# A change to a kernel

A Trainium2 kernel in Tile. Each change is traced through the code before it is run; then its result is given, and at the end why.

## The inputs

From the reference program:

~~~python
D_MODEL = 2048
BATCH = 1
SEQ = 256
DEPTH = 1
D_MIX = D_MODEL
HEAD_DIM = 128
ATT_HEADS = (D_MIX // 2) // HEAD_DIM
D_ATT = ATT_HEADS * HEAD_DIM
D_RNN = D_MIX - D_ATT
RNN_BLOCKS = 8
RNN_BLOCK = D_RNN // RNN_BLOCKS
CONV_WIDTH = 4
LRU_C = 8.0
Q_BLOCK = 128
COL_Q = 0
COL_K = COL_Q + D_ATT
COL_V = COL_K + D_ATT
COL_F = COL_V + D_ATT
COL_RX = COL_F + ATT_HEADS
COL_RG = COL_RX + D_RNN
D_IN_PROJ = COL_RG + D_RNN
N_GROUPS = 4
EXPERTS_PER_GROUP = 8
N_EXPERTS = N_GROUPS * EXPERTS_PER_GROUP
TOP_K_INNER = 2
D_EXPERT = D_MODEL // 8
D_PLE = 256
FORGET_BIAS_INIT = 2.0
EPS = 1e-6
kernel_name = "hymba_fox_rglru_hmoe_layer"
_drawn_inputs = setup_inputs
def setup_inputs(seed: int = 0) -> dict:
    key = jax.random.key(seed)
    ks = jax.random.split(key, 32)
    f32 = jnp.float32
    def nrm(k, shape, scale):
        return jax.random.normal(k, shape, f32) * scale
    def gain(k, shape):
        return 1.0 + 0.02 * jax.random.normal(k, shape, f32)
    u = jax.random.uniform(ks[12], (DEPTH, D_RNN), f32, 0.9, 0.999)
    s_lam = u ** (1.0 / LRU_C)
    lru_lambda = jnp.log(s_lam) - jnp.log1p(-s_lam)
    return {
        "x": nrm(ks[0], (BATCH, SEQ, D_MODEL), 1.0),
        "p": nrm(ks[1], (DEPTH, BATCH, SEQ, D_PLE), 1.0),
        "mix_norm": gain(ks[2], (DEPTH, D_MODEL)),
        "w_in": nrm(ks[3], (DEPTH, D_MODEL, D_IN_PROJ), D_MODEL ** -0.5),
        "b_forget": FORGET_BIAS_INIT + 0.1 * jax.random.normal(ks[4], (DEPTH, ATT_HEADS), f32),
        "q_norm": gain(ks[5], (DEPTH, HEAD_DIM)),
        "k_norm": gain(ks[6], (DEPTH, HEAD_DIM)),
        "conv_w": nrm(ks[7], (DEPTH, CONV_WIDTH, D_RNN), CONV_WIDTH ** -0.5),
        "conv_b": nrm(ks[8], (DEPTH, D_RNN), 0.02),
        "w_rec_gate": nrm(ks[9], (DEPTH, RNN_BLOCKS, RNN_BLOCK, RNN_BLOCK), RNN_BLOCK ** -0.5),
        "b_rec_gate": nrm(ks[10], (DEPTH, D_RNN), 0.02),
        "w_in_gate": nrm(ks[11], (DEPTH, RNN_BLOCKS, RNN_BLOCK, RNN_BLOCK), RNN_BLOCK ** -0.5),
        "b_in_gate": nrm(ks[13], (DEPTH, D_RNN), 0.02),
        "lru_lambda": lru_lambda,
        "w_out": nrm(ks[14], (DEPTH, D_MIX, D_MODEL), D_MIX ** -0.5),
        "ffn_norm": gain(ks[15], (DEPTH, D_MODEL)),
        "w_router_group": nrm(ks[16], (DEPTH, D_MODEL, N_GROUPS), D_MODEL ** -0.5),
        "w_router_expert": nrm(ks[17], (DEPTH, D_MODEL, N_EXPERTS), D_MODEL ** -0.5),
        "w_expert_gate": nrm(ks[18], (DEPTH, N_EXPERTS, D_MODEL, D_EXPERT), D_MODEL ** -0.5),
        "w_expert_up": nrm(ks[19], (DEPTH, N_EXPERTS, D_MODEL, D_EXPERT), D_MODEL ** -0.5),
        "w_expert_down": nrm(ks[20], (DEPTH, N_EXPERTS, D_EXPERT, D_MODEL), D_EXPERT ** -0.5),
        "ple_norm": gain(ks[21], (DEPTH, D_MODEL)),
        "w_ple_gate": nrm(ks[22], (DEPTH, D_MODEL, D_MODEL), D_MODEL ** -0.5),
        "w_ple_up": nrm(ks[23], (DEPTH, D_PLE, D_MODEL), D_PLE ** -0.5),
    }
def setup_inputs(seed=0):
    import zlib
    import numpy as np
    out = dict(_drawn_inputs(seed))
    spreads = {}
    factors = {'mix_norm': 3.762,
     'q_norm': 6.427,
     'k_norm': 6.849,
     'b_rec_gate': 8.0,
     'b_in_gate': 8.0,
     'ffn_norm': 2.916,
     'ple_norm': 8.0}
    for name, (base, spread) in spreads.items():
        noise = np.random.default_rng([zlib.crc32(name.encode()), seed]).standard_normal(out[name].shape)
        drawn = base * np.exp(spread * noise) if base else spread * noise
        out[name] = __import__('jax').numpy.asarray(drawn.astype(out[name].dtype))
    for name, factor in factors.items():
        out[name] = (out[name] * factor).astype(out[name].dtype)
    return out
~~~

## The kernel

This version passes the check below. Parts that the changes do not touch are left out, as marked.

~~~python
from collections import deque
from contextlib import ExitStack
import concourse.bass as bass
import concourse.tile as tile
from concourse import bass_utils, mybir
from concourse.bass import ds, ts
from concourse.masks import make_identity
from concourse._compat import with_exitstack
F32 = mybir.dt.float32
F32R = mybir.dt.float32r
BF16 = mybir.dt.bfloat16
I32 = mybir.dt.int32
U32 = mybir.dt.uint32
AF = mybir.ActivationFunctionType
ALU = mybir.AluOpType
AX = mybir.AxisListType
PSUM = bass.MemoryType.PSUM
P = 128
S = 256
D = 2048
KT = D // P
NH = 8
DH = 128
NE = 32
CAP = 64
# ... lines 26 to 31 left out
LIGHT = 32
HEAVY = 4
ROUNDS = tuple((128 * r, 64, (2 * r, 2 * r + 1)) for r in range(HEAVY // 2)) + tuple(
    (64 * HEAVY + 32 * (j - HEAVY), LIGHT, tuple(range(j, j + 4))) for j in range(HEAVY, NE, 4))
SLOTS = 128 * len(ROUNDS)
BLOCKS = ((0, 512), (512, 512), (1024, 512), (1536, 256), (1792, 256))
FIXED = 4
STAGE1 = tuple((CAP, (j, j + 1)) for j in range(0, FIXED + HEAVY, 2)) + tuple(
# ... lines 40 to 55 left out
def hymba_layer_kernel(ctx, tc, x, xT, gains, w_in, w_f, rnn_v, w_gates, qk_g, b_f, w_out,
# ... lines 57 to 63 left out
    tps = psum1.enter_context(tc.tile_pool(name="tps", bufs=4, space=PSUM))
    slots = deque([ring] * RING)
    def slot():
        pool = slots.popleft()
        slots.append(pool)
        return pool.tile([P, 2048], F32, tag="w", name="wchunk")
# ... lines 70 to 73 left out
    def bank(pool, tag):
        return pool.tile([P, 512], F32, tag=tag, name=tag)
# ... lines 76 to 84 left out
    order = ExitStack()
    order.enter_context(tc.manual_schedule(engines={mybir.EngineType.SP}))
# ... lines 87 to 92 left out
    wk = w1.enter_context(tc.tile_pool(name="wk", bufs=1, side="right"))
# ... lines 94 to 111 left out
    def X(kt):
# ... lines 113 to 123 left out
    for _ in range(WARM):
# ... lines 125 to 138 left out
        for tb in range(2):
            nc.sync.dma_start(h[:, tb, :], x[tb * P:(tb + 1) * P, :])
        ss = wk.tile([P, 2], F32, name="ss")
        for tb in range(2):
# ... lines 143 to 145 left out
        ps = bank(tps, "t")
        for tb in range(2):
# ... lines 148 to 158 left out
    def proj_chT(nb, mid=None):
        ps = [bank(acc, "acc") for _ in range(2)]
        for kc in range(4):
# ... lines 162 to 170 left out
            for j in range(4):
# ... lines 172 to 174 left out
                for blk in range(4):
                    o = ps[blk // 2][:, (blk % 2) * S:(blk % 2 + 1) * S]
                    cs = slice(blk * P, (blk + 1) * P)
                    first = kt == 0 and blk % 2 == 0
                    last = kt == KT - 1 and blk % 2 == 1
# ... lines 180 to 184 left out
        ps = [bank(acc, "acc") for _ in range(2)]
# ... lines 186 to 274 left out
    def forget():
# ... lines 276 to 285 left out
        ps = bank(tps, "t")
        for kt in range(KT):
# ... lines 288 to 294 left out
        ps = bank(tps, "t")
# ... lines 296 to 312 left out
        pt = bank(tps, "t")
        for tb in range(2):
# ... lines 315 to 317 left out
    def normed(ps, nm):
        ss = wk.tile([P, 2, 4], F32, tag="qss", name="qss", bufs=2)
        for tb in range(2):
# ... lines 321 to 324 left out
        sc = wk.tile([P, 2, 4], F32, tag="qsc", name="qsc", bufs=2)
# ... lines 326 to 336 left out
        for tb in range(2):
# ... lines 338 to 342 left out
        for tb in range(2):
            nc.tensor.transpose(qk[:, tb * P:(tb + 1) * P], qn[:, tb, :], ident)
        for tb in range(2):
# ... lines 346 to 392 left out
    half = []
    for g in range(2):
# ... lines 395 to 397 left out
        half.append((qn, kn, v))
# ... lines 399 to 402 left out
    def w_out_steps(nh, ps, steps):
        for st in steps:
            w = chunk(w_out[nh, st])
            for j in range(2):
                k = korder[2 * st + j]
                for n in range(2):
                    uh, ul = split_unit(w[:, (2 * j + n) * 512:(2 * j + n + 1) * 512])
                    for tb in range(2):
                        o = ps[2 * tb + n]
                        c = slice(tb * P, (tb + 1) * P)
# ... lines 413 to 416 left out
        for n in range(2):
            for tb in range(2):
                hs = h[:, tb, (2 * nh + n) * 512:(2 * nh + n + 1) * 512]
                nc.vector.tensor_tensor(hs, hs, ps[2 * tb + n], ALU.add)
    xstack.close()
# ... lines 422 to 428 stand in the diff
    dest = const2.tile([P, 2, 2, 2], F32, name="dest")
    ids = const2.tile([P, NE], I32, name="ids")
    starts = const2.tile([P, NE], I32, name="starts")
    wr = const2.tile([P, 2, 2, 2], F32, name="wr")
    scat8 = const2.tile([P, S], F32R, name="scat8")
    sort_t = tri.rearrange("p (a e) -> p a e", a=4)
    cap_t = rnnv.rearrange("p a b -> p (a b)").rearrange("p (a e) -> p a e", a=2)
    overn = const2.tile([P, 1], I32, name="overn")
    off = const2.tile([P, NE], F32, name="off")
    iota = const2.tile([P, P], F32, name="iota")
    pos01 = const2.tile([P, 2, 2], F32, name="pos01")
    ring2 = ctx.enter_context(tc.tile_pool(name="ring2", bufs=RING2, reuse_waits="tile"))
    slots.extend([ring2] * RING2)
    ps0 = [bank(acc, "acc") for _ in range(4)]
    qn, kn, v = half[1]
    for hd in range(4, 8):
        attention(hd, qn[hd - 4], kn[hd - 4], v)
    w1.close()
    r3 = ExitStack()
    ring3 = r3.enter_context(tc.tile_pool(name="ring3", bufs=RING3, reuse_waits="tile"))
    slots.extend([ring3] * RING3)
    rt = phase1.enter_context(tc.tile_pool(name="rt", bufs=1, side="right", reuse_waits="tile"))
    wrt = rt.tile([P, KT, 36], F32, name="wrt")
# ... lines 452 to 457 stand in the diff
    nc.gpsimd.memset(lower, 1.0)
    nc.gpsimd.affine_select(lower, lower, [[1, P]], ALU.is_gt, 0.0, base=0, channel_multiplier=-1)
    ones_bf = rt.tile([P, P], BF16, name="ones_bf")
    nc.gpsimd.memset(ones_bf, 1.0)
    fold = rt.tile([P, 36], F32, name="fold")
    nc.vector.tensor_tensor(fold, ident[:, 0:36], ident[:, 64:100], ALU.add)
    lgs = rt.tile([P, S], F32, name="lgs")
    nc.gpsimd.memset(lgs, 0.0)
    ss2 = rt.tile([P, 2, 4], F32, name="ss2")
    w_out_steps(0, ps0, range(8))
    w_out_evac(0, ps0)
    def router_chunk(n, lg):
        hT = rt.tile([P, 4, S], F32, tag="hT", name="hT", bufs=2)
        for a in range(2):
# ... lines 472 to 476 left out
            for b in range(2):
                kt = 4 * n + 2 * a + b
                g = gain_sb[:, 1, kt:kt + 1]
                if b == 0:
                    nc.scalar.activation(hT[:, 2 * a + b, :], ps[:, b * S:(b + 1) * S], AF.Copy, scale=g)
# ... lines 482 to 487 left out
        for tb in range(2):
            jk = rt.tile([P, 512], BF16, tag="rjk", name="rjk", bufs=2)
# ... lines 490 to 502 left out
        for tb in range(2):
# ... lines 504 to 519 left out
    hsplit = []
    def split_h(n):
        for tb in range(2):
            a = prep.tile([P, 512], F32R, tag="uh", name="hh")
            b = prep.tile([P, 512], F32R, tag="ul", name="hl")
            hs = h[:, tb, n * 512:(n + 1) * 512]
            nc.scalar.activation(a, hs, AF.Copy)
            nc.gpsimd.tensor_tensor(b, hs, a.bitcast(F32), ALU.subtract)
            hsplit.append((a, b))
# ... lines 529 to 536 left out
        ps = bank(acc, "acc")
        for _ in range(cnt):
            nc.tensor.matmul(ps[:, :P], ident, src, start=True, stop=True)
    lt = bank(tps, "t")
    for tb in range(2):
# ... lines 542 to 547 left out
    asg = const2.tile([P, 2, NE], BF16, name="asg")
    mg = const2.tile([P, 2, 8], F32, name="mg")
    me = const2.tile([P, 2, 8], F32, name="me")
    ig = rt.tile([P, 2, 8], U32, name="ig")
    ie = rt.tile([P, 2, 8], U32, name="ie")
    fi = const2.tile([P, 1], F32, name="fi")
    gm = const2.tile([P, 2, NE], F32, name="gm")
    gn = const2.tile([P, 2, NE], F32, name="gn")
    wt = const2.tile([P, 2, 8], F32, name="wt")
    ltv = lt[:, :72].rearrange("p (t e) -> p t e", t=2)
    nc.vector.tensor_copy(g8[:, :, 0:4], ltv[:, :, 0:4])
    for tb in range(2):
        nc.vector.max(mg[:, tb, :], g8[:, tb, :])
        nc.vector.max_index(ig[:, tb, :], mg[:, tb, :], g8[:, tb, :])
    grpb = grp.rearrange("p a b -> p (a b)")[:, None, :].to_broadcast([P, 2, NE])
    nc.vector.tensor_tensor(gm, grpb, ig[:, :, 0:1].to_broadcast([P, 2, NE]), ALU.not_equal)
    nc.vector.scalar_tensor_tensor(e32, gm, -NEG, ltv[:, :, 4:36], ALU.mult, ALU.add)
    for tb in range(2):
        nc.vector.max(me[:, tb, :], e32[:, tb, :])
        nc.vector.max_index(ie[:, tb, :], me[:, tb, :], e32[:, tb, :])
    nc.vector.tensor_tensor(oh, iota[:, None, None, :NE].to_broadcast([P, 2, 2, NE]),
                            ie[:, :, 0:2, None].to_broadcast([P, 2, 2, NE]), ALU.is_equal)
    nc.vector.tensor_tensor(asg, oh[:, :, 0, :], oh[:, :, 1, :], ALU.add)
    rk = bank(tps, "t")
    cn = bank(tps, "t")
    nc.tensor.matmul(rk[:, :NE], lower, asg[:, 0, :], start=True, stop=True)
    nc.tensor.matmul(rk[:, NE:2 * NE], lower, asg[:, 1, :], start=True, stop=False)
    nc.tensor.matmul(rk[:, NE:2 * NE], ones_bf, asg[:, 0, :], start=False, stop=True)
    nc.tensor.matmul(cn[:, :NE], ones_bf, asg[:, 0, :], start=True, stop=False)
    nc.tensor.matmul(cn[:, :NE], ones_bf, asg[:, 1, :], start=False, stop=True)
    keep_warm(oh.rearrange("p a b e -> p (a b e)"), 15)
    pos = rt.tile([P, 2, NE], F32, name="pos")
    fit, past = grp.rearrange("p a b -> p (a b)"), e32
    rkv = rk[:, :2 * NE].rearrange("p (t e) -> p t e", t=2)
    nc.vector.tensor_scalar(fit, cn[:, :NE], float(CAP), None, ALU.min)
    nc.vector.tensor_tensor_scan(row0, ones[:, :NE], fit, 0.0, ALU.mult, ALU.add)
    nc.vector.tensor_scalar(past, rkv, float(CAP), 4000.0, ALU.is_ge, ALU.mult)
    nc.vector.tensor_tensor(off, row0, fit, ALU.subtract)
    nc.vector.tensor_tensor(past, past, rkv, ALU.add)
    nc.vector.tensor_tensor(pos, past, off[:, None, :].to_broadcast([P, 2, NE]), ALU.add)
# ... lines 588 to 621 stand in the diff
        for tb in range(2):
            nc.vector.tensor_scalar(gm[:, tb, :], oh[:, tb, 0, :], wt[:, tb, 3:4], None, ALU.mult)
            nc.vector.scalar_tensor_tensor(gm[:, tb, :], oh[:, tb, 1, :], wt[:, tb, 4:5], gm[:, tb, :], ALU.mult, ALU.add)
# ... lines 625 to 637 stand in the diff
            nc.vector.tensor_tensor(gn, rks, cap[:, None, :].to_broadcast(two), ALU.is_ge)
            nc.vector.scalar_tensor_tensor(gn, gn, 4000.0, rks, ALU.mult, ALU.add)
            nc.vector.tensor_tensor(gn, gn, start[:, None, :].to_broadcast(two), ALU.add)
            for tb in range(2):
                nc.vector.tensor_tensor(ohd, oh[:, tb, :, :], gn[:, tb:tb + 1, :].to_broadcast(two), ALU.mult)
# ... lines 643 to 654 stand in the diff
        nc.vector.tensor_scalar(base1, ord1, float(LIGHT), float(LIGHT * (FIXED + HEAVY)), ALU.mult, ALU.min)
# ... lines 656 to 683 stand in the diff
        over = srt.tile(wide, BF16, tag="cmp", name="over")[:, 0:4, :]
        for j in range(4):
            nc.vector.tensor_scalar(over[:, j, :], free, float(CAP * j), None, ALU.is_gt)
        nc.vector.tensor_reduce(fi, over, AX.XY, ALU.add)
        nc.vector.tensor_copy(overn, fi)
    def scatter_map():
        slots.remove(ring3)
        held = ring3.tile([P, 8, S], F32R, tag="w", name="held")
        scat.extend(held[:, k, :] for k in range(8))
        scat.append(scat8)
        pt = bank(p_t, "t")
        for k in range(2):
            for tb in range(2):
                dg = mw.tile([P, P], F32, tag="q", name="dg")
                nc.vector.tensor_scalar(dg, ident, dest[:, 1, tb, k:k + 1], None, ALU.mult)
                nc.tensor.matmul(pt[:, (2 * k + tb) * P:(2 * k + tb + 1) * P], ones, dg, start=True, stop=True)
        rows = srt.tile([P, 2, S], F32, tag="cmp", name="rows")
# ... lines 701 to 707 stand in the diff
                                           ALU.is_equal, ALU.add)
    dram = ctx.enter_context(tc.tile_pool(name="dram", bufs=1, space=bass.MemoryType.DRAM))
    h1 = dram.tile([P, 2, D], F32, name="h1")
    nc.scalar.dma_start(h1, h)
    phase1.close()
    psum1.close()
    moe = ExitStack()
    mw = moe.enter_context(tc.tile_pool(name="mw", bufs=2, side="right", reuse_waits="tile"))
    gath = ExitStack()
    xsp = gath.enter_context(tc.tile_pool(name="xsp", bufs=1, side="right", reuse_waits="tile"))
    ahead, gates, gate_pools = {}, [], []
    xsT = [xsp.tile([P, 2, 512], F32, name=f"xsT{g}") for g in range(2)]
    with ExitStack() as early:
        for i, keys in enumerate(EARLY):
            pool = early.enter_context(tc.tile_pool(name=f"early{i}", bufs=len(keys), side="right", reuse_waits="tile"))
            for key in keys:
                ahead[key] = pool.tile([P, 2048], F32, tag="w", name="wchunk")
        for q in range(4):
            for e in range(FIXED):
                if (e, q) not in ahead:
                    ahead[e, q] = chunk(w_gu[e, q])
        for src in (w_pu[0], w_pu[1], w_pg[0][0], w_pg[0][1]):
            gates.append(chunk(src))
            gate_pools.append(slots.pop())
        for e, q in sum(EARLY, ()):
            nc.sync.dma_start(ahead[e, q], w_gu[e, q])
    g = 2
    for i, keys in enumerate(EARLY):
        pool = gath.enter_context(tc.tile_pool(name=f"xsp{i}", bufs=1, side="right", reuse_waits="tile"))
        xsT += [pool.tile([P, 2, 512], F32, name=f"xsT{g + k}") for k in range(2 * len(keys))]
        g += 2 * len(keys)
    srt = gath.enter_context(tc.tile_pool(name="srt", bufs=1, side="right", reuse_waits="tile"))
    p_s1, p_y, p_o, p_t = [moe.enter_context(tc.tile_pool(name=n, bufs=2, space=PSUM, reuse_waits="tile"))
                           for n in ("p_s1", "p_y", "p_o", "p_t")]
    iota256 = xsT[1][:, 1, S:]
    nc.gpsimd.iota(iota256, [[1, S]], base=0, channel_multiplier=0, allow_small_or_imprecise_dtypes=True)
    sel01 = [xsp.tile([P, 512], F32R, name=f"sel01{tb}") for tb in range(2)]
    def select(half):
        if half:
            nc.vector.tensor_scalar(pos01, pos01, -float(S), None, ALU.add)
        for tb in range(2):
# ... lines 749 to 803 stand in the diff
        nc.vector.tensor_copy(sc, pt[:, 0:2])
        return sc
    store, scat = [], []
    def hold(p):
        if p == 0:
# ... lines 809 to 837 stand in the diff
        per = 1024 // cn
        y = bank(p_y, "y")
        ws = []
        for i, j in enumerate(who):
            if i % per == 0:
                both = slot()[:, :2 * cn * min(per, len(who))].rearrange("p (i f) -> p i f", f=2 * cn)
            ex = nc.sync.value_load(sorted_id[0:1, j:j + 1], min_val=0, max_val=NE - 1)
            nc.sync.dma_start(both[:, i % per, :], w_dn[b][ds(ex, 1)].rearrange("a p f -> p (a f)"))
            ws.append(both[:, i % per, :].rearrange("p (k f) -> p k f", k=2))
        for f in range(2):
            for i, w in enumerate(ws):
                nc.tensor.matmul(y[i * width:(i + 1) * width, :cn], store[f][:, first + i * width:first + (i + 1) * width],
                                 w[:, f, :], start=f == 0, stop=f == 1)
        yh = plb.tile([P, 512], F32R, tag="yh", name="yh")[:, :cn]
        yl = plb.tile([P, 512], F32R, tag="yl", name="yl")[:, :cn]
        nc.scalar.activation(yh, y[:, :cn], AF.Copy)
        nc.vector.tensor_tensor(yl, y[:, :cn], yh.bitcast(F32), ALU.subtract)
        return r, yh, yl
    def scatter(o, p, *parts):
        for i, yy in enumerate(parts):
# ... lines 858 to 860 left out
    def ple_up(n):
        if n == 0:
            u.extend(ring2.tile([P, 2048], F32, tag="w", name="u") for _ in range(2))
            for _ in range(2):
                slots.remove(ring2)
            held_up[0] = srt.tile([P, 2 * S], F32, tag="cmp", name="pTs")
            nc.sync.dma_start(held_up[0], pT.rearrange("p a b -> p (a b)"))
        held_up[1] = gates[n // 2]
        if n % 2 == 0:
            slots.append(gate_pools[n // 2])
# ... lines 871 to 877 stand in the diff
                nc.tensor.matmul(ps, ph[:, k, cs], uh, start=k == 0, stop=False)
                nc.tensor.matmul(ps, ph[:, k, cs], ul, start=False, stop=False)
                nc.tensor.matmul(ps, pl[:, k, cs], uh, start=False, stop=k == 1)
# ... lines 881 to 946 stand in the diff
    plb = moe.enter_context(tc.tile_pool(name="plb", bufs=2, side="right", reuse_waits="tile"))
    z = plb.tile([P, 2, D], F32, name="z", bufs=1)
    ss3 = plb.tile([P, 2, len(BLOCKS)], F32, name="ss3", bufs=1)
    rstd3 = plb.tile([P, 2], F32, name="rstd3", bufs=1)
    end = len(BLOCKS) - 1
    def gate_block(b):
        c0, cn = BLOCKS[b]
        th = plb.tile([P, 4, S], F32R, tag="th", name="th")
        tl = plb.tile([P, 4, S], F32R, tag="tl", name="tl")
        for a in range(0, cn // P, 2):
            ps = bank(p_t, "t")
            pair = range(min(2, cn // P - a))
# ... lines 959 to 962 left out
            for j in pair:
                kt = c0 // P + a + j
                g = gain_sb[:, 2, kt:kt + 1]
                nc.scalar.activation(th[:, a + j, :], ps[:, j * S:(j + 1) * S], AF.Copy, scale=g)
                nc.vector.scalar_tensor_tensor(tl[:, a + j, :], ps[:, j * S:(j + 1) * S], g,
                                               th[:, a + j, :].bitcast(F32), ALU.mult, ALU.subtract)
        for tb in range(2):
            jk = plb.tile([P, 512], BF16, tag="jk", name="jk", bufs=1)
            nc.scalar.activation(jk[:, :cn], h[:, tb, c0:c0 + cn], AF.Square, accum_out=ss3[:, tb, b:b + 1])
        if b == end:
            nc.vector.tensor_reduce(rstd3, ss3, AX.X, ALU.add)
            rsqrt_mean(rstd3, rstd3, 2, D)
        return th, tl
    def gate_chunk(b, n):
        kn = BLOCKS[b][1] // P * 512
        if b == 0 and n < 2:
            slots.append(gate_pools[2 + n])
# ... lines 980 to 982 left out
        if n % 2 == 0:
            two[:] = [slot()]
# ... lines 985 to 987 left out
    def gate_step(b, n, th, tl, w, pre=()):
# ... lines 989 to 992 left out
        pool, tag = (p_s1, "s1") if n % 2 == 0 else (p_t, "t")
        parts = [(tb, 0, 512, bank(pool, tag)) for tb in range(2)]
        if final:
            parts[1:] = [(1, 0, 256, parts[1][3]), (1, 256, 256, bank(p_y, "y"))]
        for j, (tb, c0, cn, ps) in ([(j, q) for q in parts for j in range(kn)] if final else
                                    [(j, q) for j in range(kn) for q in parts]):
            if not final and tb == 0:
                uh, ul = pre[j] if j < len(pre) else split_unit(w[:, j * 512:(j + 1) * 512])
            elif final:
                uh, ul = units[j]
            cs = slice(tb * P, (tb + 1) * P)
            o, a, c = ps[:, :cn], uh[:, c0:c0 + cn], ul[:, c0:c0 + cn]
# ... lines 1005 to 1007 left out
        for tb, c0, cn, ps in parts:
            cs = slice(n * 512 + c0, n * 512 + c0 + cn)
            zz = z[:, tb, cs]
            if b == 0:
                nc.scalar.activation(zz, ps[:, :cn], AF.Copy)
            else:
                nc.vector.tensor_tensor(zz, zz, ps[:, :cn], ALU.add)
            if b == end:
                eng = nc.vector if final or (n == 2) else nc.gpsimd
                nc.scalar.activation(zz, zz, AF.Sigmoid, scale=rstd3[:, tb:tb + 1])
# ... lines 1018 to 1025 stand in the diff
        o = [bank(p_o, "o") for _ in range(2)]
        for r in range(1, len(ROUNDS)):
            step = b > 0 and r % 2 == 0
            if step:
                w = gate_chunk(b - 1, r // 2 - 1)
                pre = [split_unit(w[:, j * 512:(j + 1) * 512]) for j in range(min(2, w.shape[1] // 512))]
            nxt = down(r, b)
            scatter(o, *ready)
# ... lines 1034 to 1041 stand in the diff
            nc.vector.tensor_tensor(hs, hs, o[tb][:, :cn], ALU.add)
        if b < end:
            ready = down(0, b + 1)
        t = gate_block(b)
    ws = [gate_chunk(end, n) for n in range(4)]
    for n in range(4):
        gate_step(end, n, *t, ws[n])
    moe.close()
    r3.close()
    while ring3 in slots:
        slots.remove(ring3)
    def overflow():
        st = ExitStack()
        p_s1, p_y, p_o, p_t = [st.enter_context(tc.tile_pool(name=n, bufs=2, space=PSUM, reuse_waits="tile"))
                               for n in ("q_s1", "q_y", "q_o", "q_t")]
        mw = st.enter_context(tc.tile_pool(name="ov", bufs=2, side="right", reuse_waits="tile"))
# ... lines 1058 to 1060 left out
        caps = cap_t[:, 0, :]
        for k, pat in enumerate(([[0, 4], [1, NE]], [[CAP, 4], [0, NE]])):
            nc.gpsimd.iota(vals[:, k, :], pat, base=0, channel_multiplier=0, allow_small_or_imprecise_dtypes=True)
        first = vals[:, 1, :].rearrange("p (a e) -> p a e", a=4)
        nc.vector.tensor_tensor(first, first, caps[:, None, :].to_broadcast([P, 4, NE]), ALU.add)
        inc = mw.tile([P, 4, 128], F32, tag="q", name="inc")
        overf = inc[:, 3, :]
        for j in range(4):
            nc.vector.tensor_scalar(overf[:, j * NE:(j + 1) * NE], cap_t[:, 1, :], float(CAP * j), None, ALU.is_gt)
        nc.vector.tensor_tensor_scan(inc[:, 0, :], ones[:, :128], overf, 0.0, ALU.mult, ALU.add)
        lst = mw.tile([P, 2, 16], F32, tag="lst", name="lst", bufs=1)
        lsti = mw.tile([P, 2, 16], I32, tag="lsti", name="lsti", bufs=1)
        nc.vector.memset(lst, 0.0)
        for b in range(14):
            nc.vector.scalar_tensor_tensor(inc[:, 1, :], inc[:, 0, :], float(b + 1), overf, ALU.is_equal, ALU.mult)
# ... lines 1076 to 1079 left out
        with tc.For_i(0, nov, 1) as i:
# ... lines 1081 to 1093 left out
            xs = mw.tile([P, KT, CAP], F32, tag="oxs", name="oxs", bufs=1)
            for kt in range(KT):
                pt = bank(p_t, "t")
# ... lines 1097 to 1099 left out
            pt = bank(p_t, "t")
            for tb in range(2):
                nc.tensor.matmul(pt[:CAP, 0:2], q[:, tb, :], rc[:, 4 + 2 * tb:6 + 2 * tb], start=tb == 0, stop=tb == 1)
            sc = mw.tile([P, 3], F32, tag="sc", name="osc")
            nc.vector.tensor_copy(sc[:CAP, 0:2], pt[:CAP, 0:2])
            nc.vector.tensor_tensor(sc[:CAP, 2:3], sc[:CAP, 0:1], sc[:CAP, 1:2], ALU.mult)
            pt = bank(p_t, "t")
# ... lines 1107 to 1110 left out
            s1 = bank(p_s1, "s1")
# ... lines 1112 to 1118 left out
            sg = mw.tile([P, 256], F32, tag="sg", name="osg")
            nc.scalar.activation(sg[:CAP, :], s1[:CAP, 0:256], AF.Silu, scale=sc[:CAP, 1:2])
            hid = mw.tile([P, 256], F32, tag="hid", name="ohid")
            nc.vector.scalar_tensor_tensor(hid[:CAP, :], s1[:CAP, 256:512], sc[:CAP, 2:3], sg[:CAP, :], ALU.mult, ALU.mult)
            pt = bank(p_t, "t")
# ... lines 1124 to 1145 left out
    def ple_phase():
        st = ExitStack()
        ple = st.enter_context(tc.tile_pool(name="ple", bufs=1, side="right", reuse_waits="tile"))
        p_a = st.enter_context(tc.tile_pool(name="p_a", bufs=4, space=PSUM, reuse_waits="tile"))
        p_b = st.enter_context(tc.tile_pool(name="p_b", bufs=4, space=PSUM, reuse_waits="tile"))
# ... lines 1151 to 1173 left out
        for n in range(4):
# ... lines 1175 to 1186 left out
            for tb in range(2):
                cs = slice(n * 512, (n + 1) * 512)
                sg = ple.tile([P, 512], F32, tag="psg", name="psg", bufs=2)
# ... lines 1190 to 1242 left out
def kernel(**inputs):
# ... lines 1244 to 1248 left out
    args = [
        nc.dram_tensor(k, a.shape, mybir.dt.from_np(a.dtype), kind="ExternalInput").ap()
        for k, a in arrays.items()
    ]
    args.append(nc.dram_tensor("out", (S, D), F32, kind="ExternalOutput").ap())
# ... lines 1254 to 1257 left out
~~~

## The check

Each version is built for the chip and then run in the instruction-level simulator with its race detector on. The run must end, and the outputs must be finite and agree with the reference within bounds. A version can fail by a data race, a semaphore race, a deadlock, NaN or inf, wrong values, a read of memory that it has not written, or a refusal by the build. The simulator fills memory that was never written with NaN and refuses most reads of bytes that still belong to an earlier tile. Tile gives a tile its slot at its first write; tiles of one tag take their slots in the order in which the code first writes them, while other ready work may be reordered; a deadlock over slots is found when the kernel is built.

## Change 1, to the kernel above

~~~diff
--- before.py
+++ after.py
@@ -422,7 +422,8 @@
     const2 = ctx.enter_context(tc.tile_pool(name="const2", bufs=1, reuse_waits="tile"))
     rank_bc = const2.tile([P, 2, NE], F32, name="rank_bc")
     row0 = const2.tile([P, NE], F32, name="row0")
-    offi = const2.tile([P, NE], I32, name="offi")
+    offi = const2.tile([P, FIXED], I32, name="offi")
+    ku = const2.tile([P, NE], F32, name="ku")
     place = const2.tile([P, 3, NE], I32, name="place")
     sorted_id = const2.tile([P, NE], I32, name="sorted_id")
     slot_id = const2.tile([P, len(ROUNDS)], F32, name="slot_id")
@@ -452,6 +453,7 @@
     nc.scalar.dma_start(wrt, w_rt)
     nc.gpsimd.iota(iota, [[1, P]], base=0, channel_multiplier=0, allow_small_or_imprecise_dtypes=True)
     nc.gpsimd.iota(slot_id, [[P, len(ROUNDS)]], base=0, channel_multiplier=1, allow_small_or_imprecise_dtypes=True)
+    nc.gpsimd.iota(ku, [[512, NE]], base=0, channel_multiplier=0, allow_small_or_imprecise_dtypes=True)
     grp = rt.tile([P, 4, 8], F32, name="grp")
     nc.gpsimd.iota(grp, [[1, 4], [0, 8]], base=0, channel_multiplier=0, allow_small_or_imprecise_dtypes=True)
     lower = rt.tile([P, P], BF16, name="lower")
@@ -588,34 +590,67 @@
     pj = rt.tile([P, 2, 2, NE], F32, name="pj")
     nc.vector.tensor_tensor(pj, oh, pos[:, :, None, :].to_broadcast([P, 2, 2, NE]), ALU.mult)
     nc.vector.tensor_reduce(pos01, pj, AX.X, ALU.add)
-    nc.vector.tensor_copy(offi, off)
+    nc.vector.tensor_copy(offi, off[:, 0:FIXED])
     skey = const2.tile([P, 3, NE], F32, name="skey")
-    top = rt.tile([P, 2, 8], F32, name="top")
-    tid = rt.tile([P, 4, 8], U32, name="tid")
-    nc.vector.scalar_tensor_tensor(skey[:, 0, :], cn[:, :NE], float(NE), iota[:, :NE], ALU.mult, ALU.add)
-    nc.vector.tensor_copy(skey[:, 1, :], skey[:, 0, :])
-    nc.vector.memset(skey[:, 1, 0:FIXED], -1.0)
-    left = skey[:, 1, :]
-    for k in range(4):
-        nc.vector.max(top[:, k % 2, :], left)
-        nc.vector.max_index(tid[:, k, :], top[:, k % 2, :], skey[:, 1, :])
-        if k < 3:
-            nc.vector.scalar_tensor_tensor(skey[:, 2, :], left, top[:, k % 2, 7:8], left, ALU.is_lt, ALU.mult)
-            left = skey[:, 2, :]
-    nc.vector.tensor_copy(ids, tid.rearrange("p a b -> p (a b)"))
     rks = const2.tile([P, 2, NE], F32, name="rks")
     cns = const2.tile([P, NE], F32, name="cns")
     nc.scalar.activation(rks, rk[:, :2 * NE].rearrange("p (t e) -> p t e", t=2), AF.Copy)
     nc.scalar.activation(cns, cn[:, :NE], AF.Copy)
-    def late_routing():
-        nc.vector.tensor_scalar(gn, asg, -1000.0, 1000.0, ALU.mult, ALU.add)
-        nc.vector.tensor_tensor(rank_bc, gn, rks, ALU.add)
+    def by_rank():
+        nc.vector.scalar_tensor_tensor(skey[:, 0, :], cns, 16384.0, ku, ALU.mult, ALU.add)
+        nc.vector.tensor_scalar(skey[:, 1, :], off, 511.0, None, ALU.min)
+        nc.vector.tensor_tensor(skey[:, 0, :], skey[:, 0, :], skey[:, 1, :], ALU.add)
+        nc.vector.tensor_copy(skey[:, 1, FIXED:], skey[:, 0, FIXED:])
+        nc.vector.memset(skey[:, 1, 0:FIXED], -1.0)
+        top = skey[:, 2, :]
+        for k in range(4):
+            v = top[:, 8 * k:8 * k + 8]
+            nc.vector.max(v, skey[:, 1, :])
+            if k < 3:
+                nc.vector.scalar_tensor_tensor(skey[:, 1, :], skey[:, 1, :], v[:, 7:8], skey[:, 1, :], ALU.is_lt, ALU.mult)
+        nc.vector.tensor_copy(ku[:, 0:FIXED], skey[:, 0, 0:FIXED])
+        nc.vector.tensor_copy(ku[:, FIXED:], top[:, 0:NE - FIXED])
+        nc.vector.tensor_copy(starts, ku)
+        nc.vector.tensor_scalar(ids, starts, 9, 31, ALU.logical_shift_right, ALU.bitwise_and)
+    def by_rank_rest():
+        nc.vector.tensor_scalar(starts, starts, 511, None, ALU.bitwise_and)
+        order_, base, heavy, shift = (sort_t[:, k, :] for k in range(4))
+        row, free = cap_t[:, 0, :], cap_t[:, 1, :]
+        nc.vector.tensor_copy(row, starts)
+        wide = FIXED + HEAVY
+        for a, b, m in ((0, wide, 512 - CAP), (wide, NE, 512 - LIGHT)):
+            nc.vector.tensor_scalar(base[:, a:b], row[:, a:b], float(m), None, ALU.min)
+        nc.vector.tensor_copy(starts, base)
+        nc.vector.tensor_tensor(row, row, base, ALU.subtract)
+        nc.vector.tensor_scalar(shift, row, float(CAP - LIGHT), None, ALU.min)
+        cmp = srt.tile([P, 2, NE * FIXED], F32, tag="cmp", name="few")
+        a = cmp[:, 0, :].rearrange("p (u s) -> p u s", s=FIXED)
+        b = cmp[:, 1, :].rearrange("p (s u) -> p s u", s=FIXED)
+        nc.vector.tensor_tensor(a, ku[:, None, 0:FIXED].to_broadcast([P, NE, FIXED]),
+                                ku[:, :, None].to_broadcast([P, NE, FIXED]), ALU.is_gt)
+        nc.vector.tensor_reduce(order_, a, AX.X, ALU.add)
+        nc.vector.tensor_tensor(order_[:, FIXED:], order_[:, FIXED:], iota[:, 0:NE - FIXED], ALU.add)
+        nc.vector.tensor_tensor(b, ku[:, None, :].to_broadcast([P, FIXED, NE]),
+                                ku[:, 0:FIXED, None].to_broadcast([P, FIXED, NE]), ALU.is_gt)
+        nc.vector.tensor_reduce(order_[:, 0:FIXED], b, AX.X, ALU.add)
+        nc.vector.tensor_scalar(heavy, order_, float(HEAVY), None, ALU.is_lt)
+        nc.vector.tensor_scalar(base, order_, float(LIGHT), float(LIGHT * HEAVY), ALU.mult, ALU.min)
+        nc.vector.scalar_tensor_tensor(base, order_, float(LIGHT), base, ALU.mult, ALU.add)
+        nc.vector.tensor_scalar(free, heavy, -1.0, 1.0, ALU.mult, ALU.add)
+        nc.vector.tensor_tensor(place[:, 0, :], shift, free, ALU.mult)
+        nc.vector.tensor_copy(place[:, 1, :], base)
+        nc.vector.scalar_tensor_tensor(free, base, float(LIGHT - SLOTS), heavy, ALU.add, ALU.mult)
+        nc.vector.tensor_scalar(place[:, 2, :], free, float(SLOTS), None, ALU.add)
+    def token_weights():
         nc.vector.tensor_tensor(wt[:, :, 0:1], me[:, :, 1:2], me[:, :, 0:1], ALU.subtract)
         nc.vector.tensor_tensor(g8[:, :, 0:4], g8[:, :, 0:4], mg[:, :, 0:1].to_broadcast([P, 2, 4]), ALU.subtract)
         for tb in range(2):
             r = rstd2[:, tb:tb + 1]
             nc.scalar.activation(wt[:, tb, 1:2], wt[:, tb, 0:1], AF.Exp, scale=r)
             nc.scalar.activation(g8[:, tb, 4:8], g8[:, tb, 0:4], AF.Exp, scale=r, accum_out=wt[:, tb, 2:3])
+        nc.vector.tensor_scalar(gn, asg, -1000.0, 1000.0, ALU.mult, ALU.add)
+        nc.vector.tensor_tensor(rank_bc, gn, rks, ALU.add)
+    def token_weights_rest():
         nc.vector.scalar_tensor_tensor(wt[:, :, 3:4], wt[:, :, 1:2], 1.0, wt[:, :, 2:3], ALU.add, ALU.mult)
         nc.vector.reciprocal(wt[:, :, 3:4], wt[:, :, 3:4])
         nc.vector.tensor_tensor(wt[:, :, 4:5], wt[:, :, 3:4], wt[:, :, 1:2], ALU.mult)
@@ -625,13 +660,12 @@
             for k in range(2):
                 nc.vector.tensor_scalar(wr[:, tb, k, 0:1], wt[:, tb, 3 + k:4 + k], rstd2[:, tb:tb + 1], None, ALU.mult)
                 nc.vector.tensor_copy(wr[:, tb, k, 1:2], rstd2[:, tb:tb + 1])
-        by_count()
     def by_count():
         order_, base, heavy, shift = (sort_t[:, k, :] for k in range(4))
         cap_, free = cap_t[:, 0, :], cap_t[:, 1, :]
         wide, two = [P, NE, NE], [P, 2, NE]
         ranks, k0 = iota[:, :NE], skey[:, 0, :]
-        cmp = srt.tile(wide, BF16, name="cmp")
+        cmp = srt.tile(wide, BF16, tag="cmp", name="cmp")
         ohd = srt.tile([P, 2, NE], F32, name="ohd")
         ord1, base1, cap1 = skey[:, 1, :], skey[:, 2, :], asg[:, 0, :]
         def dests(n, cap, start):
@@ -643,12 +677,12 @@
                 nc.vector.tensor_reduce(dest[:, n, tb, :], ohd, AX.X, ALU.add)
         nc.vector.tensor_tensor(cmp, k0[:, None, :].to_broadcast(wide), k0[:, :, None].to_broadcast(wide), ALU.is_gt)
         nc.vector.tensor_reduce(ord1, cmp[:, :, FIXED:], AX.X, ALU.add)
+        yield
         nc.vector.tensor_scalar(ord1, ord1, float(FIXED), None, ALU.add)
         nc.vector.tensor_copy(ord1[:, 0:FIXED], ranks[:, 0:FIXED])
         nc.vector.tensor_scalar(cap1, ord1, float(FIXED + HEAVY), float(CAP - LIGHT), ALU.is_lt, ALU.mult)
         nc.vector.tensor_scalar(free, cap1, -1.0, float(512 - LIGHT), ALU.mult, ALU.add)
         nc.vector.tensor_tensor(row0, off, free, ALU.min)
-        nc.vector.tensor_copy(starts, row0)
         nc.vector.tensor_tensor(row0, off, row0, ALU.subtract)
         nc.vector.tensor_tensor(shift, row0, cap1, ALU.min)
         nc.vector.tensor_scalar(cap1, cap1, float(LIGHT), None, ALU.add)
@@ -656,28 +690,23 @@
         nc.vector.scalar_tensor_tensor(base1, ord1, float(LIGHT), base1, ALU.mult, ALU.add)
         nc.vector.tensor_tensor(base1, base1, row0, ALU.add)
         dests(0, cap1, base1)
+        yield
         nc.vector.tensor_reduce(order_, cmp, AX.X, ALU.add)
         nc.vector.tensor_scalar(heavy, order_, float(HEAVY), None, ALU.is_lt)
         nc.vector.tensor_scalar(cap_, heavy, float(CAP - LIGHT), float(LIGHT), ALU.mult, ALU.add)
         nc.vector.tensor_scalar(base, order_, float(LIGHT), float(LIGHT * HEAVY), ALU.mult, ALU.min)
         nc.vector.scalar_tensor_tensor(base, order_, float(LIGHT), base, ALU.mult, ALU.add)
+        yield
         nc.vector.tensor_scalar(free, heavy, -1.0, 1.0, ALU.mult, ALU.add)
         nc.vector.tensor_tensor(shift, shift, free, ALU.mult)
-        nc.vector.tensor_copy(place[:, 0, :], shift)
-        nc.vector.tensor_copy(place[:, 1, :], base)
-        nc.vector.scalar_tensor_tensor(free, base, float(LIGHT - SLOTS), heavy, ALU.add, ALU.mult)
-        nc.vector.tensor_scalar(place[:, 2, :], free, float(SLOTS), None, ALU.add)
         nc.vector.tensor_tensor(base, base, row0, ALU.add)
         nc.vector.tensor_tensor(base, base, shift, ALU.subtract)
         dests(1, cap_, base)
-    def by_count_rest():
-        order_ = sort_t[:, 0, :]
-        cap_, free = cap_t[:, 0, :], cap_t[:, 1, :]
-        wide = [P, NE, NE]
-        ranks = iota[:, :NE]
-        cmp = srt.tile(wide, BF16, name="cmp")
+        yield
+        cmp = srt.tile(wide, BF16, tag="cmp", name="cmp")
         nc.vector.tensor_tensor(cmp, ranks[:, :, None].to_broadcast(wide), order_[:, None, :].to_broadcast(wide), ALU.is_equal)
         nc.vector.tensor_tensor(cmp, cmp, ranks[:, None, :].to_broadcast(wide), ALU.mult)
+        yield
         nc.vector.tensor_reduce(free, cmp, AX.X, ALU.add)
         nc.vector.tensor_copy(sorted_id, free)
         nc.vector.tensor_tensor(free, cns, cap_, ALU.subtract)
@@ -701,7 +730,7 @@
         nc.vector.tensor_copy(rows.rearrange("p a b -> p (a b)"), pt)
         yield
         for r in range(len(ROUNDS)):
-            if r % 2 == 0 and r:
+            if r:
                 yield
             nc.vector.tensor_scalar(scat[r], rows[:, 0, :], slot_id[:, r:r + 1], None, ALU.is_equal)
             nc.vector.scalar_tensor_tensor(scat[r], rows[:, 1, :], slot_id[:, r:r + 1], scat[r].bitcast(F32),
@@ -749,55 +778,70 @@
             sl = sel01[tb][:, half * S:(half + 1) * S]
             nc.vector.tensor_scalar(sl, iota256, pos01[:, tb, 0:1], None, ALU.is_equal)
             nc.vector.scalar_tensor_tensor(sl, iota256, pos01[:, tb, 1:2], sl.bitcast(F32), ALU.is_equal, ALU.add)
-    with tc.high_priority():
-        select(0)
-    def gather(g, half):
-        if g % 2 == 0 and (g > 2 or half):
-            if g == 0:
-                hsplit.clear()
-            split_h(g // 2)
+    select(0)
+    def split_for(i):
+        if i % 2 == 1 and i < 13:
+            split_h((i + 3) // 2 % 4)
+    def gather(i):
+        half, g = divmod(i, 8)
         ps = bank(p_t, "t") if g % 2 == 0 else bank(p_o, "o")
         cols = slice(half * S, (half + 1) * S)
         for j in range(2):
-            kt = 2 * g + j
-            c = slice((kt % 4) * P, (kt % 4 + 1) * P)
+            c = slice(((2 * g + j) % 4) * P, ((2 * g + j) % 4 + 1) * P)
             for tb in range(2):
-                a, b = hsplit[2 * (g // 2) + tb]
+                a, b = hsplit[2 * (i // 2) + tb]
                 nc.tensor.matmul(ps[:, j * S:(j + 1) * S], a[:, c], sel01[tb][:, cols], start=tb == 0, stop=False)
                 nc.tensor.matmul(ps[:, j * S:(j + 1) * S], b[:, c], sel01[tb][:, cols], start=False, stop=tb == 1)
+        split_for(i)
+        return ps
+    def evacuate(i, ps):
+        half, g = divmod(i, 8)
+        cols = slice(half * S, (half + 1) * S)
         for j in range(2):
             gn_ = gain_sb[:, 1, 2 * g + j:2 * g + j + 1]
             if j == 0:
                 nc.scalar.activation(xsT[g][:, j, cols], ps[:, j * S:(j + 1) * S], AF.Copy, scale=gn_)
             else:
                 nc.vector.tensor_scalar(xsT[g][:, j, cols], ps[:, j * S:(j + 1) * S], gn_, None, ALU.mult)
-    def offsets(r, after=None):
+    def engine_of(r):
+        return nc.scalar if r in (1, 3) else nc.vector
+    def offsets(r):
         width, who = STAGE1[r]
+        eng = engine_of(r)
         if r < FIXED // 2:
-            return [nc.vector.value_load(offi[0:1, e:e + 1], min_val=0, max_val=CAP * (FIXED - 1)) for e in who]
-        with tc.issue_after(after.ins):
-            es = [nc.vector.value_load(ids[0:1, j - FIXED:j - FIXED + 1], min_val=0, max_val=NE - 1) for j in who]
-            return [nc.vector.value_load(starts[0:1, ds(e, 1)], min_val=0, max_val=512 - width) for e in es]
-    def stage1(r, g, offs, ws, s1):
+            return [eng.value_load(offi[0:1, u:u + 1], min_val=0, max_val=CAP * (FIXED - 1)) for u in who]
+        return [eng.value_load(starts[0:1, u:u + 1], min_val=0, max_val=512 - width) for u in who]
+    def copies(r, g, offs):
         width = STAGE1[r][0]
         xs = xsp.tile([P, 2, P], F32, tag="xs", name="xs", bufs=3)
         for i, o in enumerate(offs):
-            made = nc.vector.tensor_copy(xs[:, :, i * width:(i + 1) * width], xsT[g][:, :, ds(o, width)])
+            to, src = xs[:, :, i * width:(i + 1) * width], xsT[g][:, :, ds(o, width)]
+            if engine_of(r) is nc.scalar:
+                nc.scalar.activation(to, src, AF.Copy)
+            else:
+                nc.vector.tensor_copy(to, src)
+        return xs
+    def stage1(r, g, xs, ws, s1):
+        width = STAGE1[r][0]
         for j in range(2):
             kt = 2 * g + j
             for i, w in enumerate(ws):
                 k = (kt % 4) * 512
                 nc.tensor.matmul(s1[i * width:(i + 1) * width, :], xs[:, j, i * width:(i + 1) * width], w[:, k:k + 512],
                                  start=kt == 0, stop=kt == KT - 1)
-        return made
-    def slot_scalars(r):
-        pt = bank(p_t, "t")
+    def slot_masks(r):
+        masks = []
         for tb in range(2):
             q = mw.tile([P, 2, P], F32, tag="q", name="q")
             d = mw.tile([P, 2], F32, tag="d", name="d")
             nc.gpsimd.tensor_scalar(d, dest[:, 0, tb, :], float(-P * r), None, ALU.add)
             for k in range(2):
                 nc.gpsimd.tensor_scalar(q[:, k, :], iota, d[:, k:k + 1], None, ALU.is_equal)
+            masks.append(q)
+        return masks
+    def slot_scalars(masks):
+        pt = bank(p_t, "t")
+        for tb, q in enumerate(masks):
             for k in range(2):
                 nc.tensor.matmul(pt[:, 0:2], q[:, k, :], wr[:, tb, k, :], start=tb + k == 0, stop=tb + k == 2)
         sc = mw.tile([P, 2], F32, tag="sc", name="sc")
@@ -809,29 +853,30 @@
             for f in range(2):
                 slots.remove(ring3)
                 store.append(ring3.tile([P, 2048], F32, tag="w", name="store")[:, :SLOTS + LIGHT])
-    def hidden(r, s1, sc):
+    def finish(r, masks):
         width, who = STAGE1[r]
+        s1 = banks.pop(r)
+        sc = slot_scalars(masks)
         sg = mw.tile([P, 256], F32, tag="sg", name="sg")
         nc.scalar.activation(sg, s1[:, 0:256], AF.Silu, scale=sc[:, 1:2])
+        yield
         hid = mw.tile([P, 256], F32, tag="hid", name="hid")
-        made = nc.vector.scalar_tensor_tensor(hid, s1[:, 256:512], sc[:, 0:1], sg, ALU.mult, ALU.mult)
+        nc.vector.scalar_tensor_tensor(hid, s1[:, 256:512], sc[:, 0:1], sg, ALU.mult, ALU.mult)
         pt = bank(p_t, "t")
         for f in range(2):
             nc.tensor.transpose(pt[:, f * P:(f + 1) * P], hid[:, f * P:(f + 1) * P], ident)
-        for i, e in enumerate(who):
-            with tc.issue_after(made.ins):
-                at = slice(e, e + 1)
-                if r >= FIXED // 2:
-                    at = ds(nc.vector.value_load(ids[0:1, e - FIXED:e - FIXED + 1], min_val=0, max_val=NE - 1), 1)
-                at = [nc.vector.value_load(place[0:1, k, at], min_val=0, max_val=m)
-                      for k, m in enumerate((LIGHT, SLOTS - LIGHT, SLOTS)) if width == CAP or k == 1]
+        yield
+        for i, u in enumerate(who):
+            at = [nc.scalar.value_load(place[0:1, k, u:u + 1], min_val=0, max_val=m)
+                  for k, m in enumerate((LIGHT, SLOTS - LIGHT, SLOTS)) if width == CAP or k == 1]
             for f in range(2):
                 part = pt[:, f * P + i * width:f * P + (i + 1) * width]
                 if width == CAP:
-                    nc.vector.tensor_copy(store[f][:, ds(at[1], LIGHT)], part[:, ds(at[0], LIGHT)])
-                    nc.vector.tensor_copy(store[f][:, ds(at[2], LIGHT)], part[:, LIGHT:])
+                    nc.scalar.activation(store[f][:, ds(at[1], LIGHT)], part[:, ds(at[0], LIGHT)], AF.Copy)
+                    nc.scalar.activation(store[f][:, ds(at[2], LIGHT)], part[:, LIGHT:], AF.Copy)
                 else:
-                    nc.vector.tensor_copy(store[f][:, ds(at[0], LIGHT)], part)
+                    nc.scalar.activation(store[f][:, ds(at[0], LIGHT)], part, AF.Copy)
+            yield
     def down(r, b):
         c0, cn = BLOCKS[b]
         first, width, who = ROUNDS[r]
@@ -871,7 +916,7 @@
         ph, pl = [t.rearrange("p (a b) -> p a b", a=2) for t in split_unit(held_up[0])]
         units = [split_unit(held_up[1][:, (2 * (n % 2) + k) * 512:(2 * (n % 2) + k + 1) * 512]) for k in range(2)]
         for tb in range(2):
-            ps = bank(p_s1, "s1")
+            ps = bank(p_o, "o")
             cs = slice(tb * P, (tb + 1) * P)
             for k in range(2):
                 uh, ul = units[k]
@@ -881,66 +926,94 @@
             nc.scalar.activation(u[tb][:, n * 512:(n + 1) * 512], ps, AF.Copy)
     def s1_bank(r):
         return bank(p_y, "y") if r in (2, 3) else bank(p_s1, "s1")
-    def finish_round(r):
-        hold(r)
-        hidden(r, banks.pop(r), slot_scalars(r))
+    order.close()
+    order.enter_context(tc.manual_schedule(engines={
+        mybir.EngineType.SP, mybir.EngineType.PE, mybir.EngineType.DVE, mybir.EngineType.Activation}))
     pairs = FIXED // 2
-    banks = {r: s1_bank(r) for r in range(pairs)}
-    offs = [offsets(r) for r in range(pairs)]
-    for g in range(8):
-        gather(g, 0)
-        for r in range(pairs):
-            made = stage1(r, g, offs[r], [ahead[e, g // 2] for e in STAGE1[r][1]], banks[r])
-        if g == 1:
-            anchor = made
-    with tc.issue_after(anchor.ins):
-        late_routing()
-        select(1)
-    behind = deque(range(pairs))
+    last = len(STAGE1) - 1
+    banks, offs, who, ws, todo = {}, {}, {}, {}, deque()
+    def experts(r):
+        return [nc.sync.value_load(ids[0:1, u:u + 1], min_val=0, max_val=NE - 1) for u in STAGE1[r][1]]
+    def fetch(r, q):
+        if r < pairs:
+            return [ahead[e, q] for e in STAGE1[r][1]]
+        if q == 0:
+            who[r] = experts(r)
+        got = []
+        for e in who[r]:
+            got.append(slot())
+            nc.sync.dma_start(got[-1], w_gu[ds(e, 1), q].rearrange("a p f -> p (a f)"))
+        return got
+    def step():
+        while todo and next(todo[0], todo) is todo:
+            todo.popleft()
+    hold(0)
+    counts = by_count()
+    for r in range(pairs):
+        offs[r] = offsets(r)
+        banks[r] = s1_bank(r)
+    ps = gather(0)
+    evacuate(0, ps)
+    for i in range(16):
+        g = i % 8
+        first = pairs * (i // 8)
+        if i == 8:
+            for r in range(pairs, 2 * pairs):
+                banks[r] = s1_bank(r)
+        nxt = gather(i + 1) if i < 15 else None
+        xs = [copies(r, g, offs[r]) for r in range(first, first + pairs)]
+        if i < 15:
+            evacuate(i + 1, nxt)
+        for r in range(first, first + pairs):
+            if g % 2 == 0:
+                ws[r] = fetch(r, g // 2)
+            stage1(r, g, xs[r - first], ws[r], banks[r])
+        if i == 0:
+            by_rank()
+        elif i == 1:
+            by_rank_rest()
+        elif i == 2:
+            token_weights()
+        elif i == 3:
+            token_weights_rest()
+        elif i < 8:
+            next(counts, None)
+        if i == 6:
+            select(1)
+            for r in range(pairs, 2 * pairs):
+                offs[r] = offsets(r)
+            masks = slot_masks(0)
+        if i == 7:
+            todo.append(finish(0, masks))
+        if i == 11:
+            todo.append(finish(1, slot_masks(1)))
+        if i in (14, 15):
+            next(counts, None)
+        if i >= 8:
+            step()
+    offs[2 * pairs] = offsets(2 * pairs)
     parts = scatter_map()
-    def experts(r):
-        return [nc.sync.value_load(ids[0:1, j - FIXED:j - FIXED + 1], min_val=0, max_val=NE - 1) for j in STAGE1[r][1]]
-    def fetch(who, q):
-        ws = []
-        for e in who:
-            ws.append(slot())
-            nc.sync.dma_start(ws[-1], w_gu[ds(e, 1), q].rearrange("a p f -> p (a f)"))
-        return ws
-    both = range(pairs, pairs + HEAVY // 2)
-    offs, who, ws = {}, {}, {}
-    for r in both:
+    for r in range(2 * pairs, last + 1):
         banks[r] = s1_bank(r)
-        offs[r], who[r] = offsets(r, made), experts(r)
-    for g in range(8):
-        gather(g, 1)
-        for r in both:
-            if g % 2 == 0:
-                ws[r] = fetch(who[r], g // 2)
-            made = stage1(r, g, offs[r], ws[r], banks[r])
-        if g == 1:
-            with tc.issue_after(made.ins):
-                by_count_rest()
-        if g % 4 == 3:
-            finish_round(behind.popleft())
-    behind.extend(both)
-    last = len(STAGE1) - 1
-    for r in range(both[-1] + 1, last + 1):
-        banks[r] = s1_bank(r)
-        offs, who = offsets(r, made), experts(r)
+        if r > 2 * pairs:
+            todo.append(finish(r - 1, masks))
         for g in range(8):
             if g % 2 == 0:
-                ws = fetch(who, g // 2)
-            made = stage1(r, g, offs, ws, banks[r])
-            if g == 1 and r < last:
-                with tc.issue_after(made.ins):
-                    next(parts, None)
-            if g % 4 == 3 and behind:
-                finish_round(behind.popleft())
-        behind.append(r)
-        if r == last - 1:
-            finish_round(behind.popleft())
-            for n in range(4):
-                ple_up(n)
+                ws[r] = fetch(r, g // 2)
+            xs = copies(r, g, offs[r])
+            stage1(r, g, xs, ws[r], banks[r])
+            if r == 2 * pairs and g in (0, 4):
+                todo.append(finish(r - 2 + g // 4, slot_masks(r - 2 + g // 4)))
+            step()
+            if r > 2 * pairs and g >= 3:
+                next(parts, None)
+            if r == last - 1 and g % 2 == 0:
+                ple_up(g // 2)
+            if r < last and g == 6:
+                offs[r + 1] = offsets(r + 1)
+        masks = slot_masks(r)
+    order.close()
+    order.enter_context(tc.manual_schedule(engines={mybir.EngineType.SP, mybir.EngineType.PE}))
     for _ in parts:
         pass
     gath.close()
@@ -1018,8 +1091,6 @@
                 eng.tensor_tensor(zz, zz, u[tb][:, cs], ALU.mult)
                 eng.tensor_tensor(zz, zz, h[:, tb, cs], ALU.add)
                 nc.sync.dma_start(out[tb * P:(tb + 1) * P, cs], zz)
-    order.close()
-    order.enter_context(tc.manual_schedule(engines={mybir.EngineType.SP, mybir.EngineType.PE}))
     t, two = None, []
     ready = down(0, 0)
     for b, (c0, cn) in enumerate(BLOCKS):
@@ -1034,8 +1105,9 @@
             ready = nxt
             if step:
                 gate_step(b - 1, r // 2 - 1, *t, w, pre)
-            if behind and r == 4:
-                finish_round(behind.popleft())
+            if b == 0 and r == 2:
+                for _ in finish(last, masks):
+                    pass
         scatter(o, *ready)
         for tb in range(2):
             hs = h[:, tb, c0:c0 + cn]
~~~

### Trace

1. Hunks in order.
- const2: `offi` shrinks to [P, 4] and `ku` [P, 32] F32 is added.
- rt: gpsimd iota fills `ku` with 512·u; `top` and `tid` go.
- Routing: `by_rank`, `by_rank_rest`, `token_weights` and `token_weights_rest` are new; `ids`, `starts` and `place` are now indexed by rank position u.
- `by_count` becomes a generator of six segments; `cmp` takes tag "cmp" in srt (bufs=1).
- `scatter_map` yields every round.
- `gather`/`evacuate`, `copies`, `slot_masks` and `finish` are split up; rounds 1 and 3 and the store copies move to ScalarE.
- `ple_up` uses p_o.
- The main loop is pipelined with SP, PE, DVE and ACT in code order; the last `finish` moves to b=0, r=2.

2. Key arithmetic. `skey[:, 0, :]` = cns·16384 + 512u + min(off, 511). The largest is 256·16384 + 512·31 + 511 = 4,210,687, under 2^24, so fp32 and the I32 copy are exact. Shifting by 9 and masking with 31 returns u, since 16384 = 32·512. `starts & 511` returns the offset. The count leads and u breaks ties, the order of the old key, so `k0` in `by_count` ranks alike.

3. Does the four-pass max give 28 distinct keys? Taken entries become 0, fixed ones stay −1 (is_lt gives 1·−1), and every free key is at least 512·4. Passes 1 to 3 give 24, and pass 4 gives the last 4 and then zeros. `top[:, 0:NE - FIXED]` takes exactly the 28. The in-place form reads and writes the same elements.

4. `by_rank_rest`. Order for u ≥ 4 is (fixed keys greater) + (u−4); for u < 4 it is all keys greater. Base at order 31 is 992 + 128 = 1120 = `SLOTS - LIGHT` (9 rounds, SLOTS 1152). A heavy unit gets base+32 and any other gets 1152, inside the store's 1184 columns. `starts` is capped at 448 for u < 8 and 480 beyond, matching `max_val=512 - width`. Place 0 is at most 32. An off of 512 clipped to 511 occurs only for an empty expert. The values agree with what `dests` assumes.

5. Lifetimes of scratch. `skey[:, 1]` and `skey[:, 2]` are reused by `by_count` only after the max passes were done and `ku` was copied from `skey[:, 0]` and `skey[:, 2]` at i=0. `asg` is overwritten as `cap1` at i=5, after `token_weights` (i=2) read it. `sort_t` and `cap_t` are refilled in segments 2 and 3 after `place` was written at i=1. `cns` and `off` are in const2, so `phase1.close()` does not take them.

6. Generator counts. `by_count` runs at i = 4, 5, 6, 7, 14, 15: six calls for five yields, so it ends at i=15. dest[:,0] is ready at i=5 and `slot_masks(0)` is at i=6; `wr` is ready at i=3. The tag "cmp" goes few, cmp, cmp, over, rows, pTs, each dead before the next is written: `parts` needs ten calls and gets five in r=5 and five in r=6, while pTs comes at r=8.

7. Split halves. The old `gather` split nothing before g=4, so n=0 and n=1 are already in `hsplit`. `split_for` adds n = 2, 3, 0, 1, 2, 3 at i = 1, 3, 5, 7, 9, 11. `gather(4)` needs entries 4, 5 (added at i=1), `gather(8)` entries 8, 9 (i=5), `gather(14)` entries 14, 15 (i=11). All are present, and each split follows the last gather of the half whose slots it takes.

8. Does early evacuation hang on overlaid memory? The xsp{i} pools lie where the early `ahead` tiles lay, and `evacuate(2)` now precedes `stage1(·, 1)`, which may still read `ahead[e, 0]`. The evacuation would wait for that stage1 on PE. PE needs only `xs = [copies(r, g, offs[r]) ...]`, emitted ahead of `evacuate(i + 1, nxt)` on both DVE and ACT. At i=3 `evacuate(4)` waits at most for stage1 of g=3, with copies already issued. The old code wrote xsT[4] before stage1 of g=4, so no later reader can sit under it. No cycle.

9. xs has three buffers, two used per trip: the second copy of trip i+1 reuses the first tile of trip i, whose stage1 is earlier on PE. `select(1)` at i=6 precedes `gather(8)` at i=7, and `iota256` (xsT[1], columns 256 up) is overwritten only by `evacuate(9)` at i=8.

10. PSUM banks. p_s1 serves rounds 0, 1, 4, 5, and so on. `finish(0)` runs i=8 to 11, ending at 12, when `finish(1)` starts; its s1 reads are done by i=13. Round 4 opens after i=15. In r=4 `finish(2)` starts at g=0 and `finish(3)` at g=4; in r=5 `finish(4)` reads its bank by g=1, before round 6. p_t: gather 10 at i=9, the transposes at i=9, gather 12 at i=11 into the slot released at i=9; two suffice. At r=5 g=3 `scatter_map` takes the slot that `slot_scalars` released. p_o is free of gathers by r=8.

11. Tag "q": each pair of masks is read in part 1 of `finish` before the next pair is made; the `dg` tiles come at r=5 g=3, between masks 4 (used at g=0) and masks 5 (made at the end). Masks 9 survive to b=0, r=2, since `parts` is exhausted by then.

12. Ring slots. `hold(0)` takes two ring3 entries before any fetch, but the store's first write is at i=10, after that trip's fetch; the `ahead` chunks were consumed by i=7. The ring sizes are left out. Could `ple_up(1)`'s gate chunk block the fetch that takes the entry appended at g=0? If that fetch waits, the gate's reader is a split behind only ACT, DVE or Pool work that rests on earlier PE work, so it still runs. The same holds at g=6, where `finish(7)` has finished its copies. No cycle shows.

13. Legality. Store copies read PSUM and write SBUF on ScalarE, which may do both; GpSimd touches only SBUF in `slot_masks`. Shift and mask act on I32 tiles, which the Trainium skill's raw-bit mode describes as exact on the lane. The `value_load` on `nc.scalar` feeds ScalarE accesses only. Net SBUF growth is about a hundred bytes.

14. Late `finish(last)`. Units 28 to 31 have order at least 24, so slots start at 24·32 + 128 = 896. Downs 0 to 2 read below 384, and down 7, the first to need 896, comes later.

15. Weighing. No step found a fault. The riskiest access is `evacuate(i + 1, nxt)` into memory under early chunks, closed by the copies issued before it; after that come the unseen ring sizes and the use of integer immediates. The forecast is that the version passes.

Verdict before the run: it passes the check (chance of passing: 75 in 100).

### Result

The version passed the check. It also gave the right result on a Trainium2 chip.

## Why change 1 passed

A near version deadlocked:

~~~text
DeadlockException: Deadlock detected!
Tile pTs_6290 (needed by I-6291, InstDMACopy from kernel.py::912) is waiting for a slot of tag 'cmp' of pool 'srt' (bufs=1); all of that tag's slots are held by rows_5519.
Tile q_6853 (needed by I-6856, InstTensorScalarPtr from kernel.py::839) is waiting for a slot of tag 'q' (without tag= or offset=, a tile's tag is its name) of pool 'mw' (bufs=2); all of that tag's slots are held by q_6608, q_6613.
If the tiles on a line above must be live at the same time, raise bufs= for their tag or give some of them another tag.
  line 1326, in kernel: with tile.TileContext(nc) as tc:
~~~

From that version to this one:

~~~diff
--- before.py
+++ after.py
@@ -1006,5 +1006,5 @@
                 todo.append(finish(r - 2 + g // 4, slot_masks(r - 2 + g // 4)))
             step()
-            if r > 2 * pairs and g in (3, 5):
+            if r > 2 * pairs and g >= 3:
                 next(parts, None)
             if r == last - 1 and g % 2 == 0:
~~~

The `srt` pool has one slot for tag "cmp". `rows` holds it until the last `scat[r]` is built, and `ple_up(0)` at r=8, g=0 wants it for `held_up[0]` ("pTs"). `scatter_map` yields once after filling `rows` and eight times in its nine rounds, so it ends on its tenth call. With `if r > 2 * pairs and g >= 3:` the calls are five in r=5 and five in r=6, so `rows` is dead at r=6, g=7.

In the near version, `g in (3, 5)` gives two calls per round: six by r=8, g=0, with `scat[5]` to `scat[8]` still to read `rows`. The message says just that: pTs waits while `rows_5519` holds the slot. The last `rows` reads come at r=9, g=5 on VectorE, kept in code order behind `copies`, whose three `xs` buffers wait for matmuls. PE is kept in order too and stands at the `ple_up(0)` matmuls, which need pTs. The second line is likely a consequence: the masks of round 9 wait for those of round 8, whose PE readers stand behind the same matmuls.

The deciding rule, from the code and the message: a one-slot tag must see its holder's last read issued before the next holder's write or consumers block an ordered engine that this read waits behind, directly or through other work.

The trace in hindsight. The forecast was right. Step 6 decided it: "`parts` needs ten calls and gets five in r=5 and five in r=6, while pTs comes at r=8" recounts correctly, although it received one line while the riskiest place was named elsewhere.

Step 13 is false at "Net SBUF growth is about a hundred bytes": per partition and before padding, `offi` falls from 128 to 16 bytes and `ku` adds 128, so const2 grows by 16, while `rt` loses 192 with `top` and `tid`.

Step 7 infers the first two splits, step 8 rests on `EARLY`, and step 12 on the ring sizes and `split_unit`, all left out. The pass settles those doubts about slots and integer immediates for this version.

To carry over. When a generator's steps are spread over a loop with engines held in code order, count its calls up to the first write of the next tile of a one-slot tag it uses, and check that the last read of the old tile is already issued.
